# A change to a kernel

A Trainium2 kernel in raw Bass. Each change is traced through the code before it is run; then its result is given, and at the end why.

## The inputs

From the reference program:

~~~python
D_MODEL = 2048
BATCH = 1
SEQ = 256
DEPTH = 2
N_MIXERS = 4
WIDTH = D_MODEL
EPS = 1e-6
CONV_WIDTH = 31
HG_HEAD_DIM = 128
HG_HEADS = WIDTH // HG_HEAD_DIM
HG_CHUNK = 64
DA_HEAD_DIM = 128
DA_HEADS = WIDTH // (2 * DA_HEAD_DIM)
DA_V_DIM = 2 * DA_HEAD_DIM
ROPE_THETA = 500000.0
ROPE_DIM = DA_HEAD_DIM // 4
Q_BLOCK = 128
FN_GROUPS = 8
FN_GROUP_DIM = WIDTH // FN_GROUPS
N_CONV = len(range(0, DEPTH, N_MIXERS))
N_HGRN = len(range(1, DEPTH, N_MIXERS))
N_DIFF = len(range(2, DEPTH, N_MIXERS))
N_FNET = len(range(3, DEPTH, N_MIXERS))
DEPTH_2 = 1
NUM_MIXERS = 2
ATT_HEAD_DIM = 64
ATT_Q_HEADS = D_MODEL // ATT_HEAD_DIM
ATT_KV_HEADS = ATT_Q_HEADS // 8
ATT_GROUP = ATT_Q_HEADS // ATT_KV_HEADS
WINDOW = 128
ATT_BLOCK = WINDOW
ROPE_THETA_2 = 10000.0
QKV_WIDTH = (ATT_Q_HEADS + 2 * ATT_KV_HEADS) * ATT_HEAD_DIM
SSM_D_INNER = 2 * D_MODEL
SSM_HEAD_DIM = 64
SSM_HEADS = SSM_D_INNER // SSM_HEAD_DIM
SSM_GROUPS = 8
SSM_HEADS_PER_GROUP = SSM_HEADS // SSM_GROUPS
def setup_inputs(seed=0):
    out = dict(first_inputs(seed))
    for name, value in second_inputs(seed + 1).items():
        if name != "x":
            out[name + "_2"] = value
    return out
def setup_inputs(seed=0):
    import zlib
    import numpy as np
    out = dict(_drawn_inputs(seed))
    spreads = {}
    factors = {'conv_norm': 3.629,
     'conv_dw_b': 2.884,
     'conv_ln_g': 4.503,
     'conv_ln_b': 5.29,
     'hgrn_o_norm': 5.939,
     'mixer_norm_2': 8.0,
     'ffn_norm_2': 6.002,
     'attn_q_norm_2': 8.0,
     'attn_k_norm_2': 8.0,
     'attn_sinks_2': 41.104}
    for name, (base, spread) in spreads.items():
        noise = np.random.default_rng([zlib.crc32(name.encode()), seed]).standard_normal(out[name].shape)
        drawn = base * np.exp(spread * noise) if base else spread * noise
        out[name] = jnp.asarray(drawn.astype(out[name].dtype))
    for name, factor in factors.items():
        out[name] = (out[name] * factor).astype(out[name].dtype)
    return out
~~~

## The kernel

This version passes the check below. Parts that the changes do not touch are left out, as marked.

~~~python
from contextlib import ExitStack
import numpy as np
import concourse.bass as bass
from concourse import mybir
F32 = mybir.dt.float32
F32R = mybir.dt.float32r
I32 = mybir.dt.int32
ACT = mybir.ActivationFunctionType
ALU = mybir.AluOpType
AX = mybir.AxisListType
P = 128
D = 2048
S = 256
TB = S // P
KT = D // P
GC = 512
CK = 2
CPG = KT // CK
SLOTS = 4
EPS = 1e-6
TAPS = 31
PAD = TAPS // 2
VP = S + 2 * PAD + 2
HPG = GC // P
HD = 64
QH = D // HD
KVH = QH // 8
D_FF = 5632
FKT = D_FF // P
FJ = D_FF // GC
FCH = FKT // CK
LEVELS = [64, 32, 16, 8, 4, 2, 1]
TWO_PI = 2 * np.pi
LN_MIN = 2.0 ** -64
(R_DWB, R_LNG, R_LNB, R_NORM0, R_NORM1, R_NORM2, R_NORM3, R_F0, R_F1, R_B0, R_B1) = range(TAPS, TAPS + 11)
ROWS = TAPS + 11
class Phase:
    def __init__(self, iters, per_iter, chunk0, pair0, uses0, chunks=CPG, lead=0):
        self.chunk0, self.pair0, self.uses0 = chunk0, pair0, uses0
        assert iters == 1 or per_iter % 2 == 0
        self.uses_per = [sum(self.pair(k) == p for k in range(per_iter)) for p in range(2)]
        head = [(k, c) for cs in (range(chunks - 4), (chunks - 4, chunks - 3), (chunks - 2, chunks - 1))
                for k in range(lead) for c in cs]
        self.seq = head + [(k, c) for k in range(lead, per_iter) for c in range(chunks)]
        self.last = {k: i for i, (k, c) in enumerate(self.seq) if c == chunks - 1}
        self.chunks = chunks
        self.chunk1 = chunk0 + iters * len(self.seq)
        self.uses1 = [uses0[p] + iters * self.uses_per[p] for p in range(2)]
    def pair(self, k):
        return (self.pair0 + k) % 2
    def base(self, j):
        return self.chunk0 + j * len(self.seq)
    def done(self, j, k):
        return self.base(j) + self.last[k] + 1
    def use(self, j, k):
        return self.uses0[self.pair(k)] + j * self.uses_per[self.pair(k)] + k // 2
    def end(self, k):
        return self.last[k] + 1
def phases():
    out, chunk, pair, uses = {}, 0, 0, [0, 0]
    for name, iters, per, more in (
            ("conv_ab", 4, 2, {}), ("conv_z", 1, 4, {}), ("conv_out", 1, 4, {}), ("hgrn", 4, 4, {}),
            ("hgrn_z", 1, 4, {}), ("hgrn_out", 1, 4, {}), ("kv_q", 1, 5, {}), ("att_out", 1, 4, {"lead": 2}),
            ("gate_up", FJ, 2, {}), ("down", 1, 4, {"chunks": FCH})):
        out[name] = Phase(iters, per, chunk, pair, uses, **more)
        pair = out[name].pair(iters * per)
        chunk, uses = out[name].chunk1, out[name].uses1
    return out
def is_first(j):
    return isinstance(j, int) and j == 0
class Hooks(dict):
    def put(self, tick, step):
        self.setdefault(tick, []).append(step)
        return self
    def later(self, ticks):
        return Hooks({t - ticks: steps for t, steps in self.items() if t >= ticks})
    def with_(self, other):
        for t, steps in other.items():
            self.setdefault(t, []).extend(steps)
        return self
def build(nc, t, out):
    ph = phases()
    ctx = ExitStack()
    with ctx:
        def sb(stack, name, shape, dt=F32):
            return stack.enter_context(nc.sbuf_tensor(name, shape, dt))
        def sem(name):
            return ctx.enter_context(nc.semaphore(name))
# ... lines 89 to 91 left out
        x = sb(ctx, "x", [P, TB, D])
        h_hi = sb(ctx, "h_hi", [P, KT, S], F32R)
        h_lo = sb(ctx, "h_lo", [P, KT, S], F32R)
        fg = sb(ctx, "fg", [P, TB, GC])
        ident = sb(ctx, "ident", [P, P])
        feat = sb(ctx, "feat", [P, KT, ROWS])
        eps = sb(ctx, "eps", [P, 1])
        ssq = sb(ctx, "ssq", [P, TB, 4])
        rms = sb(ctx, "rms", [P, 2, TB])
        rs = sb(ctx, "rs", [P, 4, TB])
        none = sb(ctx, "none", [P, 2])
        mix = ExitStack()
        y_hi = sb(mix, "y_hi", [P, KT, S], F32R)
        ones = sb(mix, "ones", [P, P])
        lmask = sb(mix, "lmask", [P, len(LEVELS), P], I32)
        wmask = sb(mix, "wmask", [P, 3 * P])
        inv_freq = sb(mix, "inv_freq", [P, HD // 2])
        onorm = sb(mix, "onorm", [P, P])
        qkn = sb(mix, "qkn", [P, 2, HD])
        sinks = sb(mix, "sinks", [P, QH])
        posi = sb(mix, "posi", [P, TB], I32)
        lbt = sb(mix, "lbt", [P, 2, 2, KT])
        cs = sb(mix, "cs", [P, 2, TB, HD // 2])
        conv_s = ExitStack()
        y_lo = sb(conv_s, "y_lo", [P, KT, S], F32R)
        vpad = sb(conv_s, "vpad", [P, KT, VP])
        cy = sb(conv_s, "cy", [P, KT, S])
        szt = sb(conv_s, "szt", [P, KT, S])
        atok = sb(conv_s, "atok", [P, TB, GC])
        sg = sb(conv_s, "sg", [P, TB, GC])
        rows = cy[0:ROWS, 0:8, :].rearrange("p a b -> p (a b)")
        ln_std = sb(conv_s, "ln_std", [P, S])
        ln_rstd = sb(conv_s, "ln_rstd", [P, S])
        conv_s.close()
        hs = ExitStack()
        o_all = sb(hs, "o_all", [P, 4, TB, GC])
        qtok = sb(hs, "qtok", [P, TB, GC])
        aftok = sb(hs, "aftok", [P, TB, GC])
        abtok = sb(hs, "abtok", [P, TB, GC])
        vtok = sb(hs, "vtok", [P, TB, GC])
        sz = sb(hs, "sz", [P, TB, GC])
        qT = sb(hs, "qT", [P, HPG, S])
        kf = sb(hs, "kf", [P, HPG, S])
        kb = sb(hs, "kb", [P, HPG, S])
        Bc = sb(hs, "Bc", [P, HPG, S])
        Xc = sb(hs, "Xc", [P, HPG, S])
        E = sb(hs, "E", [P, 2, 2, HPG, S])
        ST = sb(hs, "ST", [P, 2, HPG, 2, P])
        ssh = sb(hs, "ssh", [P, 3, 2 * HPG])
        hs.close()
        yl2 = ExitStack()
        hy_lo = sb(yl2, "hy_lo", [P, KT, S], F32R)
        apad = sb(yl2, "apad", [P, 5, TB, GC])
# ... lines 145 to 153 left out
        PT = sb(yl2, "PT", [P, 2, 3 * P])
        rot = sb(yl2, "rot", [P, 2, 4, TB, HD // 2])
        ang = sb(yl2, "ang", [P, 3, TB, HD // 2])
        posf = sb(yl2, "posf", [P, TB])
        ast = sb(yl2, "ast", [P, 9, 16])
        yl2.close()
        mix.close()
        f_hi = sb(ctx, "f_hi", [P, FKT, S], F32R)
        f_lo = sb(ctx, "f_lo", [P, FKT, S], F32R)
        acc = ctx.enter_context(nc.psum_tensor("acc", [P, 2, TB, GC], F32))
        T = ctx.enter_context(nc.psum_tensor("T", [P, 4, 512], F32))
        T01 = T[:, 0:2, :]
        T23 = T[:, 2:4, :]
        raw_in = [sem(f"raw_in{s}") for s in range(SLOTS)]
        hi_ready, split_ready, chunk_used = sem("hi_ready"), sem("split_ready"), sem("chunk_used")
        pair_free = [sem("pair_free0"), sem("pair_free1")]
        small_in, table_in, x_in = sem("small_in"), sem("table_in"), [sem(f"x_in{k}") for k in range(4)]
        const_ready, feat_T, feat_ready = sem("const_ready"), sem("feat_T"), sem("feat_ready")
        lb_diff, lb_ready = sem("lb_diff"), sem("lb_ready")
        x_done = sem("x_done")
        n_sq, n_ms, n_std, n_rstd, n_T, n_hi, n_lo = (sem(f"norm_{s}") for s in ("sq", "ms", "std", "rstd", "T", "hi", "lo"))
        c_a, c_sg, c_v, c_T, c_pad, c_tap = (sem(f"conv_{s}") for s in ("a", "sg", "v", "T", "pad", "tap"))
        c_z, c_zT, c_zc, c_mean, c_d, c_sq, c_var, c_std, c_n, c_act, c_g, c_hi, c_lo = (
            sem(f"ln_{s}") for s in ("z", "zT", "zc", "mean", "d", "sq", "var", "std", "n", "act", "g", "hi", "lo"))
        g_raw, g_T, g_act, g_aff, g_D, g_E, g_G, g_mm, g_S = (
            sem(f"hgrn_{s}") for s in ("raw", "T", "act", "aff", "D", "E", "G", "mm", "S"))
        g_av, g_o, g_ss, g_std, g_on, g_z, g_y, g_yT, g_hi, g_lo = (
            sem(f"hgrn_{s}") for s in ("av", "o", "ss", "std", "on", "z", "y", "yT", "yhi", "ylo"))
        a_cs, a_ang, a_ev, a_sq, a_ss, a_std, a_rp, a_T, a_cp = (
            sem(f"att_{s}") for s in ("cs", "ang", "ev", "sq", "ss", "std", "rope", "T", "cp"))
        a_s, a_sm, a_m, a_p, a_sink, a_pt, a_ptc, a_o, a_y, a_yT, a_hi, a_lo = (
            sem(f"att_{s}") for s in ("s", "sm", "m", "p", "sink", "pt", "ptc", "o", "y", "yT", "yhi", "ylo"))
        f_g, f_y, f_T, f_h, f_l = (sem(f"ffn_{s}") for s in ("g", "y", "T", "hi", "lo"))
        out_ready, out_done = sem("out_ready"), sem("out_done")
        def rounded(ap):
            return ap.bitcast(F32)
        def flat(ap):
            return ap.rearrange("p a b -> p (a b)")
        def group_columns(k):
            return slice(k * GC, (k + 1) * GC)
        def slots(base, i):
            return base + i, i % SLOTS, base * (16 // SLOTS) + 16 * (i // SLOTS + 1)
        block = ctx.enter_context(nc.Block())
        @block.sync
        def _(sp):
# ... lines 199 to 201 left out
            def stream(name, j, source):
                base = ph[name].base(j)
                for i, (k, c) in enumerate(ph[name].seq):
                    n, slot, _ = slots(base, i)
                    W, col = source(k)
                    if not (isinstance(n, int) and n < SLOTS):
                        sp.wait_ge(split_ready, n - SLOTS + 1)
                    sp.dma_start(raw[:, slot, :, :], W[c * CK * P:(c + 1) * CK * P, bass.ds(col, GC)]
                                 .rearrange("(k p) n -> p k n", p=P)).then_inc(raw_in[slot], 16)
            W = t["conv_w_in"][0]
            ab = lambda j: stream("conv_ab", j, lambda k: (W, k * D + j * GC))
            ab(0)
            with sp.Fori(1, 4) as j:
                ab(j)
            stream("conv_z", 0, lambda k: (W, 2 * D + k * GC))
            stream("conv_out", 0, lambda k: (t["conv_w_out"][0], k * GC))
# ... lines 218 to 232 left out
        def _(pool):
            nc.gpsimd.memset(eps[:, :], EPS).then_inc(const_ready, 1)
            nc.gpsimd.memset(ones[:, :], 1.0 / D).then_inc(const_ready, 1)
            nc.gpsimd.memset(vpad[:, :, :], 0.0).then_inc(const_ready, 1)
        @block.tensor
        def _(pe):
            def transposes(dst, src, done):
                for q in range(4):
                    for tb in range(TB):
                        at = (q % 2) * S + tb * P
                        last = nc.tensor.transpose(dst[:, q // 2, at:at + P], src[:, tb, q * P:(q + 1) * P], ident[:, :])
                last.then_inc(done, 1)
            def stream(name, j, hi, lo, hooks=None, need=None):
                p = ph[name]
                base = p.base(j)
                for i, (k, c) in enumerate(p.seq):
                    n, slot, _ = slots(base, i)
                    if need is not None and k == 0:
                        need(c)
                    if c == 0 and not (isinstance(p.use(j, k), int) and p.use(j, k) == 0):
                        pe.wait_ge(pair_free[p.pair(k)], 2 * p.use(j, k))
                    pe.wait_ge(split_ready, n + 1)
                    for kk in range(CK):
                        for tb in range(TB):
                            kt = c * CK + kk
                            o, a = acc[:, p.pair(k), tb, :], slice(tb * P, (tb + 1) * P)
                            nc.tensor.matmul(o, hi[:, kt, a], w_hi[:, slot, kk, :], start=kt == 0, stop=False)
                            nc.tensor.matmul(o, hi[:, kt, a], w_lo[:, slot, kk, :], start=False, stop=False)
                            last = nc.tensor.matmul(o, lo[:, kt, a], w_hi[:, slot, kk, :], start=False,
                                                    stop=kt == p.chunks * CK - 1)
                    last.then_inc(chunk_used, 1)
                    for f in (hooks or {}).get(i, ()):
                        f()
            def x_turn(s, k, free=None):
                if s == 0:
                    pe.wait_ge(x_in[k], 16)
                else:
                    pe.wait_ge(x_done, 4 * (s - 1) + k + 1)
                if k and s:
                    pe.wait_ge(n_lo, 4 * s + k)
                elif k > 1:
                    pe.wait_ge(n_lo, k - 1)
                if free is not None:
                    pe.wait_ge(*free)
                transposes(T23 if s == 0 and k % 2 else T01, x[:, :, group_columns(k)], n_T)
            def x_turns(name, s, free):
                at = Hooks()
                for k in range(4):
                    at.put(ph[name].end(k) + (4 if ph[name].last[k] == ph[name].last.get(0, 0) + 2 else 2),
                           lambda k=k: x_turn(s, k, free if k == 0 else None))
                return at
            def normed(s):
                return lambda c: pe.wait_ge(n_lo, 4 * s + c // 2 + 1)
            pe.wait_ge(small_in, 16 * 11)
            for kt in range(KT):
                last = nc.tensor.transpose(T[:, 2 + kt // 8, (kt % 8) * ROWS:(kt % 8 + 1) * ROWS],
                                           rows[:, kt * P:(kt + 1) * P], ident[0:ROWS, 0:ROWS])
            last.then_inc(feat_T, 1)
            x_turn(0, 0)
            pe.wait_ge(feat_ready, 2)
            x_turn(0, 1)
            def v_turn(j):
                pe.wait_ge(c_v, j + 1)
                if not is_first(j):
                    pe.wait_ge(c_pad, 2 * j)
                transposes(T01, atok, c_T)
            def ab(j):
                if is_first(j):
                    stream("conv_ab", j, h_hi, h_lo, Hooks().put(0, lambda: x_turn(0, 2)).put(1, lambda: x_turn(0, 3)), normed(0))
                else:
                    stream("conv_ab", j, h_hi, h_lo, Hooks().put(4, lambda: v_turn(j - 1)))
            ab(0)
            with pe.Fori(1, 4) as j:
                ab(j)
            def z_turn(k):
                pe.wait_ge(c_z, k + 1)
                if k == 0:
                    pe.wait_ge(c_pad, 8)
                else:
                    pe.wait_ge(c_zc, 2 * k)
                transposes(T01, sg, c_zT)
            def mean(j):
                pe.wait_ge(c_tap, 4 * TAPS * (j + 1))
                for kt in range(4 * j, 4 * j + 4):
                    last = nc.tensor.matmul(T[:, 2, 0:S], ones[:, :], cy[:, kt, :], start=kt == 0, stop=kt == KT - 1)
                if j == 3:
                    last.then_inc(c_mean, 1)
            def variance():
                for q in range(4):
                    pe.wait_ge(c_sq, q + 1)
                    for i in range(4):
                        last = nc.tensor.matmul(T[:, 3, 0:S], ones[:, :],
                                                (atok, sg)[q % 2].rearrange("p a (b c) -> p (a b) c", c=S)[:, i, :],
                                                start=q == 0 and i == 0, stop=q == 3 and i == 3)
                    last.then_inc(c_var, 1)
            at = Hooks().put(4, lambda: v_turn(3)).put(9, lambda: mean(0)).put(10, lambda: mean(1)).put(11, lambda: mean(2))
            for k in range(3):
                at.put(8 * k + 12, lambda k=k: z_turn(k))
            stream("conv_z", 0, h_hi, h_lo, at)
            z_turn(3)
            mean(3)
            variance()
            stream("conv_out", 0, y_hi, y_lo, x_turns("conv_out", 1, (c_zc, 8)), lambda c: pe.wait_ge(c_lo, c // 2 + 1))
            def turn(j, i, src):
                pe.wait_ge(g_raw, 4 * j + i + 1)
                if i == 2:
                    pe.wait_ge(g_act, 5 * j + 1)
                elif i == 0 and not is_first(j):
                    pe.wait_ge(g_o, 2 * j)
                transposes(T23 if i == 1 else T01, src, g_T)
            def level(j, l):
                pe.wait_ge(g_G, 9 * j + l + 1)
                if l:
                    pe.wait_ge(g_S, 9 * j + l)
                e = E[:, l % 2, :, :, :]
                for h in range(HPG):
                    for b in range(2):
# ... lines 350 to 352 left out
                        q = qT[:, h, tl] if l == 1 else e[:, 1, h, tl]
                        last = nc.tensor.matmul(o, e[:, 0, h, sl], q, start=True, stop=True)
                last.then_inc(g_mm, 1)
            def av(j):
                pe.wait_ge(g_S, 9 * j + 9)
                for h in range(HPG):
                    v = lambda s: vtok[:, s, h * P:(h + 1) * P]
                    for tb in range(TB):
                        o = T[:, tb, h * P:(h + 1) * P]
                        nc.tensor.matmul(o, ST[:, 1, h, tb, :], v(tb), start=True, stop=False)
                        last = nc.tensor.matmul(o, ST[:, 0, h, 1 - tb, :], v(1 - tb), start=False, stop=True)
                last.then_inc(g_av, 1)
            def process(j):
                at = Hooks().put(0, lambda: turn(j, 0, qtok)).put(1, lambda: turn(j, 1, aftok)).put(3, lambda: turn(j, 2, abtok))
                for l in range(9):
                    at.put(10 + 2 * l, lambda l=l: level(j, l))
                return at.put(28, lambda: av(j))
            def qaai(j):
                if is_first(j):
                    stream("hgrn", j, h_hi, h_lo, x_turns("conv_out", 1, None).later(32), normed(1))
                else:
                    stream("hgrn", j, h_hi, h_lo, process(j - 1))
# ... lines 375 to 377 left out
            def gated_turn(k):
                pe.wait_ge(g_y, k + 1)
                if k:
                    pe.wait_ge(g_lo, 2 * k)
                transposes(T23, sz, g_yT)
# ... lines 383 to 388 left out
            def k_turn():
                pe.wait_ge(a_rp, 1)
                for h in range(KVH):
                    for tb in range(TB):
                        last = nc.tensor.transpose(T[:, h // 2, (h % 2) * S + tb * P:(h % 2) * S + tb * P + P],
                                                   kdup[:, tb, h, :, :].rearrange("p a b -> p (a b)"), ident[:, :])
                last.then_inc(a_T, 1)
            def q_turn(g):
                pe.wait_ge(a_rp, g + 2)
                pe.wait_ge(a_cp, 2)
                if g:
                    pe.wait_ge(a_ptc, 8 * g)
                transposes(T01, ar, a_T)
# ... lines 402 to 412 left out
            def turn_p(g, i):
                for h in (2 * i, 2 * i + 1):
# ... lines 415 to 419 left out
                    for b in range(3):
                        last = nc.tensor.transpose(T[:, h % 2, b * P:(b + 1) * P], sm[:, h, b * P:(b + 1) * P], ident[:, :])
                    last.then_inc(a_pt, 1)
            def mix_v(g, i):
                for h in (2 * i, 2 * i + 1):
                    pe.wait_ge(a_ptc, 8 * g + h + 1)
                    v = lambda tb: kvtok[:, tb, S + g * HD:S + (g + 1) * HD]
                    o = lambda tb: T[:, 2 + tb, h * HD:(h + 1) * HD]
                    nc.tensor.matmul(o(0), PT[:, h % 2, 0:P], v(0), start=True, stop=True)
                    nc.tensor.matmul(o(1), PT[:, h % 2, P:2 * P], v(0), start=True, stop=False)
                    nc.tensor.matmul(o(1), PT[:, h % 2, 2 * P:3 * P], v(1), start=False, stop=True).then_inc(a_o, 1)
            def y_turn(g):
                pe.wait_ge(a_y, g + 1)
                transposes(T23, ay, a_yT)
# ... lines 434 to 447 left out
            def f_turn(j):
                pe.wait_ge(f_y, j + 1)
                if not is_first(j):
                    pe.wait_ge(f_l, 2 * j)
                transposes(T01, fg, f_T)
            def gu(j):
                if is_first(j):
                    stream("gate_up", j, h_hi, h_lo, x_turns("att_out", 3, None).later(32), normed(3))
                else:
                    stream("gate_up", j, h_hi, h_lo, Hooks().put(3, lambda: f_turn(j - 1)))
# ... lines 458 to 463 left out
        def _(act):
            A = nc.scalar.activation
# ... lines 466 to 481 left out
            def stream(name, j, hooks=None):
                base = ph[name].base(j)
                for i in range(len(ph[name].seq)):
                    n, slot, loads = slots(base, i)
                    act.wait_ge(raw_in[slot], loads)
                    if not (isinstance(n, int) and n < SLOTS):
                        act.wait_ge(chunk_used, n - SLOTS + 1)
                    A(w_hi[:, slot, :, :], raw[:, slot, :, :], ACT.Copy).then_inc(hi_ready, 1)
                    for f in (hooks or {}).get(i, ()):
                        f()
            def evacuate(name, j, k, norm, dst, func=ACT.Copy, done=None):
                act.wait_ge(n_rstd, norm + 1)
                act.wait_ge(chunk_used, ph[name].done(j, k))
                for tb in range(TB):
                    A(dst[:, tb, :], acc[:, ph[name].pair(k), tb, :], func, scale=rs[:, norm, tb:tb + 1]).then_inc(pair_free[ph[name].pair(k)], 1)
                nc.scalar.drain().then_inc(done, 1)
            def x_hi(s, k):
                act.wait_ge(n_T, 4 * s + k + 1)
                bank = 2 * (k % 2) if s == 0 else 0
                for q in range(4):
                    kt = 4 * k + q
                    last = A(h_hi[:, kt, :], T[:, bank + q // 2, (q % 2) * S:(q % 2 + 1) * S], ACT.Copy,
                             scale=feat[:, kt, R_NORM0 + s:R_NORM0 + s + 1])
                last.then_inc(n_hi, 1)
            def x_squares(s, k):
                if s == 0:
                    act.wait_ge(x_in[k], 16)
                else:
                    act.wait_ge(x_done, 4 * (s - 1) + k + 1)
                nc.scalar.drain()
                for tb in range(TB):
                    last = A(fg[:, tb, :], x[:, tb, group_columns(k)], ACT.Square, accum_out=ssq[:, tb, k:k + 1])
                last.then_inc(n_sq, 1)
            def x_std(s):
                if s == 0:
                    act.wait_ge(const_ready, 3)
                act.wait_ge(n_ms, s + 1)
                A(rms[:, 1, :], rms[:, 0, :], ACT.Sqrt, scale=1.0 / D, bias=eps[:, 0:1]).then_inc(n_std, 1)
            def x_norm(name, s):
                at = Hooks()
                for k in range(4):
                    e = ph[name].end(k)
                    at.put(e + 3, lambda k=k: x_squares(s, k)).put(e + 4, lambda k=k: x_hi(s, k))
                return at.put(ph[name].end(3) + 5, lambda: x_std(s))
            act.wait_ge(feat_T, 1)
            for b in range(2):
                A(feat[:, 8 * b:8 * b + 8, :].rearrange("p a b -> p (a b)"), T[:, 2 + b, 0:8 * ROWS], ACT.Copy).then_inc(feat_ready, 1)
            act.wait_ge(feat_ready, 2)
            def bounds_out():
                act.wait_ge(lb_diff, 2)
                for d in range(2):
                    A(lbt[:, d, 1, :], lbt[:, d, 0, :], ACT.Sigmoid, scale=-1.0)
                    A(lbt[:, d, 0, :], lbt[:, d, 0, :], ACT.Sigmoid).then_inc(lb_ready, 1)
            def pad_copy(j):
                act.wait_ge(c_T, j + 1)
                for b in range(2):
                    A(vpad[:, bass.ds(4 * j + 2 * b, 2), PAD:PAD + S], T[:, b, :].rearrange("p (a b) -> p a b", a=2),
                      ACT.Copy).then_inc(c_pad, 1)
            def a_out(j):
                if not is_first(j):
                    act.wait_ge(c_T, j)
                evacuate("conv_ab", j, 0, 0, atok, ACT.Copy, c_a)
            def b_out(j):
                evacuate("conv_ab", j, 1, 0, sg, ACT.Sigmoid, c_sg)
            def ab(j):
                at = Hooks()
                if is_first(j):
                    for k in range(4):
                        at.put(k, lambda k=k: x_hi(0, k)).put(4 + k // 2, lambda k=k: x_squares(0, k))
                    at.put(6, lambda: x_std(0)).put(7, tables).put(12, bounds_out)
                else:
                    at.put(2, lambda: b_out(j - 1)).put(6, lambda: pad_copy(j - 1))
                stream("conv_ab", j, at.put(10, lambda: a_out(j)))
            ab(0)
            with act.Fori(1, 4) as j:
                ab(j)
            def z_out(k):
                if k:
                    act.wait_ge(c_zT, k)
                evacuate("conv_z", 0, k, 0, sg, ACT.Silu, c_z)
            def z_copy(k):
                act.wait_ge(c_zT, k + 1)
                for b in range(2):
                    A(szt[:, 4 * k + 2 * b:4 * k + 2 * b + 2, :].rearrange("p a b -> p (a b)"), T[:, b, :],
                      ACT.Copy).then_inc(c_zc, 1)
            at = Hooks().put(2, lambda: b_out(3)).put(6, lambda: pad_copy(3))
            for k in range(3):
                at.put(8 * k + 10, lambda k=k: z_out(k)).put(8 * k + 15, lambda k=k: z_copy(k))
            stream("conv_z", 0, at)
            def layer_norm():
                z_out(3)
                z_copy(3)
                for q in range(4):
                    act.wait_ge(c_d, q + 1)
                    if q >= 2:
                        act.wait_ge(c_var, q - 1)
                    A(flat((atok, sg)[q % 2]), flat(cy[:, 4 * q:4 * q + 4, :]), ACT.Square).then_inc(c_sq, 1)
                act.wait_ge(c_var, 4)
                A(ln_std[:, :], T[:, 3, 0:S], ACT.Sqrt, bias=eps[:, 0:1]).then_inc(c_std, 1)
                for q in range(2):
                    ln_act(q)
                ln_hi(0)
            def ln_act(q):
                act.wait_ge(c_n, q + 1)
                for kt in range(4 * q, 4 * q + 4):
                    last = A(cy[:, kt, :], cy[:, kt, :], ACT.Silu, scale=feat[:, kt, R_LNG:R_LNG + 1], bias=feat[:, kt, R_LNB:R_LNB + 1])
                last.then_inc(c_act, 1)
            def ln_hi(q):
                act.wait_ge(c_g, q + 1)
                A(y_hi[:, 4 * q:4 * q + 4, :], cy[:, 4 * q:4 * q + 4, :], ACT.Copy).then_inc(c_hi, 1)
            at = Hooks().put(3, layer_norm).put(4, lambda: ln_hi(1)).put(4, lambda: ln_act(2)).put(5, lambda: ln_hi(2))
            at.put(5, lambda: ln_act(3)).put(6, lambda: ln_hi(3))
            stream("conv_out", 0, at.with_(x_norm("conv_out", 1)))
            def raw_out(j, k, dst):
                if not is_first(j):
                    if k < 3:
                        act.wait_ge(g_T, 3 * (j - 1) + k + 1)
                    else:
                        act.wait_ge(g_av, j)
                evacuate("hgrn", j, k, 1, dst, ACT.Copy, g_raw)
            def q_copy(j):
                act.wait_ge(g_T, 3 * j + 1)
                if not is_first(j):
                    act.wait_ge(g_mm, 9 * j)
                A(flat(qT[:, :, :]), flat(T01), ACT.Copy).then_inc(g_act, 1)
            def gates(j, d):
                act.wait_ge(g_T, 3 * j + 2 + d)
                if not is_first(j):
                    act.wait_ge(g_on, j)
                s = Bc[:, :, :] if d == 0 else E[:, 1, 0, :, :]
                a = (T23, T01)[d]
                A(flat(s), flat(a), ACT.Sigmoid)
                A(flat((kf, kb)[d][:, :, :]), flat(a), ACT.Sigmoid, scale=-1.0).then_inc(g_act, 1)
            def ln(j, d):
                act.wait_ge(g_aff, 2 * j + d + 1)
                s = Bc[:, :, :] if d == 0 else E[:, 1, 0, :, :]
                A(flat(s), flat(s), ACT.Ln).then_inc(g_act, 1)
            def exp(j, l):
                act.wait_ge(g_D, 8 * j + max(l, 1))
                e = E[:, l % 2, :, :, :].rearrange("p a b c -> p (a b c)")
                A(e, e, ACT.Exp).then_inc(g_E, 1)
            def take(j, l):
                act.wait_ge(g_mm, 9 * j + l + 1)
                if l == 0 and not is_first(j):
                    act.wait_ge(g_av, j)
                A(ST[:, l, :, :, :].rearrange("p a b c -> p (a b c)"), flat(T01), ACT.Copy).then_inc(g_S, 1)
            def o_out(j):
                act.wait_ge(g_av, j + 1)
                A(flat(E[:, 1, 0, :, :]), flat(T01), ACT.Copy).then_inc(g_o, 1)
                A(flat(E[:, 1, 1, :, :]), flat(T01), ACT.Square).then_inc(g_o, 1)
            def o_std(j):
                act.wait_ge(g_ss, j + 1)
                A(ssh[:, 1, :], ssh[:, 0, :], ACT.Sqrt, scale=1.0 / P, bias=eps[:, 0:1]).then_inc(g_std, 1)
            def process(j):
                at = Hooks().put(3, lambda: q_copy(j)).put(4, lambda: gates(j, 0)).put(6, lambda: gates(j, 1))
                at.put(6, lambda: ln(j, 0)).put(8, lambda: ln(j, 1)).put(10, lambda: exp(j, 0))
                for l in range(2):
                    at.put(13 + 2 * l, lambda l=l: take(j, l))
                for l in range(2, 9):
                    at.put(11 + 2 * l, lambda l=l: exp(j, l))
                return at.put(30, lambda: o_out(j)).put(31, lambda: o_std(j))
            def qaai(j):
                at = x_norm("conv_out", 1).later(32) if is_first(j) else Hooks().put(0, lambda: raw_out(j - 1, 3, vtok)).with_(process(j - 1))
                for k, dst in enumerate((qtok, aftok, abtok)):
                    at.put(8 * k + 10, lambda k=k, dst=dst: raw_out(j, k, dst))
                stream("hgrn", j, at)
# ... lines 648 to 650 left out
            def hz_out(k):
                if k:
                    act.wait_ge(g_yT, k)
                evacuate("hgrn_z", 0, k, 1, sz, ACT.Silu, g_z)
            def hz_hi(k):
                act.wait_ge(g_yT, k + 1)
                for b in range(2):
                    A(flat(y_hi[:, 4 * k + 2 * b:4 * k + 2 * b + 2, :]), T[:, 2 + b, :], ACT.Copy).then_inc(g_hi, 1)
            at = Hooks().put(0, lambda: raw_out(3, 3, vtok)).with_(process(3))
            for k in range(4):
                at.put(8 * k + 10, lambda k=k: hz_out(k)).put(8 * k + 13, lambda k=k: hz_hi(k))
            stream("hgrn_z", 0, at)
            def sines():
                act.wait_ge(a_ang, 1)
                A(cs[:, 0, :, :].rearrange("p a b -> p (a b)"), ang[:, 0, :, :].rearrange("p a b -> p (a b)"), ACT.Sin)
                A(cs[:, 1, :, :].rearrange("p a b -> p (a b)"), ang[:, 1, :, :].rearrange("p a b -> p (a b)"), ACT.Sin).then_inc(a_cs, 1)
            stream("hgrn_out", 0, at.later(32).with_(x_norm("hgrn_out", 2)).put(16, sines))
            def q_out(g):
                if g >= 0:
                    act.wait_ge(a_rp, g + 1)
                src = kvtok if g < 0 else aq
                evacuate("kv_q", 0, g + 1, 2, src, ACT.Copy, a_ev)
                w = KVH * HD if g < 0 else GC
                A(asq[:, :, 0:w], src[:, :, 0:w], ACT.Square).then_inc(a_sq, 1)
            def q_std(g):
                act.wait_ge(a_ss, g + 2)
                w = 2 * KVH if g < 0 else 16
                A(ast[:, 1, 0:w], ast[:, 0, 0:w], ACT.Sqrt, scale=1.0 / HD, bias=eps[:, 0:1]).then_inc(a_std, 1)
            def qk_copy(g):
                act.wait_ge(a_T, g + 2)
                dst = kT if g < 0 else aqT
                for b in range(2):
                    A(flat(dst[:, 2 * b:2 * b + 2, :]), T[:, b, :], ACT.Copy).then_inc(a_cp, 1)
            def exps(g, h0, h1):
                act.wait_ge(a_m, g + 1)
# ... lines 686 to 692 left out
            def p_copy(g, i):
                for h in (2 * i, 2 * i + 1):
                    act.wait_ge(a_pt, 8 * g + h + 1)
                    if 8 * g + h >= 2:
                        act.wait_ge(a_o, 8 * g + h - 1)
                    A(PT[:, h % 2, :], T[:, h % 2, 0:3 * P], ACT.Copy).then_inc(a_ptc, 1)
            def y_out_hi(g):
                act.wait_ge(a_yT, g + 1)
                for b in range(2):
                    A(flat(y_hi[:, 4 * g + 2 * b:4 * g + 2 * b + 2, :]), T[:, 2 + b, :], ACT.Copy).then_inc(a_hi, 1)
            at = Hooks()
            for g in range(-1, 4):
# ... lines 705 to 721 left out
            def g_out(j):
                if not is_first(j):
                    act.wait_ge(f_T, j)
                evacuate("gate_up", j, 0, 3, fg, ACT.Silu, f_g)
            def f_hi_out(j):
                act.wait_ge(f_T, j + 1)
                for b in range(2):
                    A(f_hi[:, bass.ds(4 * j + 2 * b, 2), :], T[:, b, :].rearrange("p (a b) -> p a b", a=2),
                      ACT.Copy).then_inc(f_h, 1)
            def gu(j):
                at = x_norm("att_out", 3).later(32) if is_first(j) else Hooks().put(5, lambda: f_hi_out(j - 1))
                stream("gate_up", j, at.put(10, lambda: g_out(j)))
# ... lines 734 to 738 left out
        def _(dve):
            V = nc.vector
            TT = nc.vector.tensor_tensor
            STT = nc.vector.scalar_tensor_tensor
            def settle():
                return nc.vector.drain()
            def stream(name, j, hooks=None):
                base = ph[name].base(j)
                for i in range(len(ph[name].seq)):
                    n, slot, _ = slots(base, i)
                    dve.wait_ge(hi_ready, n + 1)
                    TT(w_lo[:, slot, :, :], raw[:, slot, :, :], rounded(w_hi[:, slot, :, :]), ALU.subtract).then_inc(split_ready, 1)
                    for f in (hooks or {}).get(i, ()):
                        f()
            def low(dst, src, hi, done):
                TT(dst, src, rounded(hi), ALU.subtract).then_inc(done, 1)
            def x_lo(s, k):
                dve.wait_ge(n_hi, 4 * s + k + 1)
                bank = 2 * (k % 2) if s == 0 else 0
                for q in range(4):
                    kt = 4 * k + q
                    last = STT(out=h_lo[:, kt, :], in0=T[:, bank + q // 2, (q % 2) * S:(q % 2 + 1) * S],
                               scalar=feat[:, kt, R_NORM0 + s:R_NORM0 + s + 1], in1=rounded(h_hi[:, kt, :]),
                               op0=ALU.mult, op1=ALU.subtract)
                last.then_inc(n_lo, 1)
            def residual(name, k):
                dve.wait_ge(chunk_used, ph[name].done(0, k))
                for tb in range(TB):
                    TT(x[:, tb, group_columns(k)], acc[:, ph[name].pair(k), tb, :], x[:, tb, group_columns(k)],
                       ALU.add).then_inc(pair_free[ph[name].pair(k)], 1)
                settle().then_inc(out_ready if name == "down" else x_done, 1)
            def x_sums(s):
                dve.wait_ge(n_sq, 4 * (s + 1))
                V.tensor_reduce(rms[:, 0, :], ssq[:, :, :], AX.X, ALU.add).then_inc(n_ms, 1)
            def x_rstd(s):
                dve.wait_ge(n_std, s + 1)
                V.reciprocal(rs[:, s, :], rms[:, 1, :]).then_inc(n_rstd, 1)
            def x_norm(name, s):
                at = Hooks()
                for k in range(4):
                    e = ph[name].end(k)
                    at.put(e + 2, lambda k=k: residual(name, k)).put(e + 5, lambda k=k: x_lo(s, k))
                return at.put(ph[name].end(3) + 4, lambda: x_sums(s)).put(ph[name].end(3) + 6, lambda: x_rstd(s))
            def v_out(j):
                dve.wait_ge(c_a, j + 1)
                dve.wait_ge(c_sg, j + 1)
                TT(atok[:, :, :], atok[:, :, :], sg[:, :, :], ALU.mult).then_inc(c_v, 1)
            def taps(j, part, parts):
                n = 4 * TAPS
                for i in range(part * n // parts, (part + 1) * n // parts):
                    tap, q = i // 4, i % 4
                    kt = bass.ds(4 * j + q, 1)
                    y, v = flat(cy[:, kt, :]), flat(vpad[:, kt, tap:tap + S])
                    w = flat(feat[:, kt, tap:tap + 1])
                    if tap == 0:
                        if i == 0:
                            dve.wait_ge(c_pad, 2 * (j + 1))
                        V.tensor_scalar(y, v, w, flat(feat[:, kt, R_DWB:R_DWB + 1]), ALU.mult, ALU.add).then_inc(c_tap, 1)
                    else:
                        dve.wait_ge(c_tap, j * n + i - 3)
                        STT(out=y, in0=v, scalar=w, in1=y, op0=ALU.mult, op1=ALU.add).then_inc(c_tap, 1)
            def bounds_in():
                for d, (r0, r1) in enumerate(((R_F0, R_F1), (R_B0, R_B1))):
                    TT(lbt[:, d, 0, :], feat[:, :, r1], feat[:, :, r0], ALU.subtract).then_inc(lb_diff, 1)
            def ab(j, oldest):
                at = Hooks()
                if is_first(j):
                    for k in range(4):
                        at.put(k, lambda k=k: x_lo(0, k))
                    at.put(5, lambda: x_sums(0)).put(6, lambda: x_rstd(0)).put(8, bounds_in)
                else:
                    at.put(3, lambda: v_out(j - 1))
                    for c in range(8):
                        if not oldest:
                            at.put(c, lambda c=c: taps(j - 2, 8 + c, 16))
                        at.put(8 + c, lambda c=c: taps(j - 1, c, 16))
                stream("conv_ab", j, at)
            dve.wait_ge(feat_ready, 2)
            ab(0, False)
            ab(1, True)
            with dve.Fori(2, 4) as j:
                ab(j, False)
            at = Hooks().put(3, lambda: v_out(3))
            for c in range(8):
                at.put(c, lambda c=c: taps(2, 8 + c, 16))
# ... lines 824 to 826 left out
            def block_of(q):
                return cy[:, 4 * q:4 * q + 4, :]
            def layer_norm():
                settle()
# ... lines 831 to 842 left out
            def ln_gate(q):
                dve.wait_ge(c_zc, 8)
                dve.wait_ge(c_act, q + 1)
                TT(block_of(q), block_of(q), szt[:, 4 * q:4 * q + 4, :], ALU.mult).then_inc(c_g, 1)
            def ln_lo(q):
                dve.wait_ge(c_hi, q + 1)
                low(y_lo[:, 4 * q:4 * q + 4, :], block_of(q), y_hi[:, 4 * q:4 * q + 4, :], c_lo)
# ... lines 850 to 866 left out
            def scans(j):
                dve.wait_ge(g_act, 5 * j + 5)
                lf = E[:, 1, 0, :, :]
                for h in range(HPG):
                    V.tensor_tensor_scan(Bc[:, h, :], Bc[:, h, :], Bc[:, h, :], 0.0, ALU.add, ALU.bypass)
                    V.tensor_tensor_scan(Xc[:, h, 1:S], lf[:, h, 0:S - 1], lf[:, h, 0:S - 1], 0.0, ALU.add, ALU.bypass)
                V.memset(Xc[:, :, 0:1], 0.0)
                settle()
            def halves(a, c):
                v = a.rearrange("p h (b two c) -> p (h b) two c", two=2, c=c)
                return v[:, :, 0, :], v[:, :, 1, :]
            def bounds(c):
                n = HPG * S // (2 * c)
                f = halves(Bc[:, :, :], c)[0][:, :, c - 1:c]
                b = halves(Xc[:, :, :], c)[1][:, :, 0:1]
                return f.to_broadcast([P, n, c]), b.to_broadcast([P, n, c])
            def width(l):
                return P if l == 0 else LEVELS[l - 2]
# ... lines 885 to 912 left out
            def take(j, l):
                settle()
                dve.wait_ge(g_mm, 9 * j + l + 1)
                ps = flat(T01)
                V.memset(none[:, :], 0.0)
                V.copy_predicated(ST[:, 1, :, :, :].rearrange("p a b c -> p (a b) c"),
                                  lmask[:, l - 2, :].unsqueeze(1).to_broadcast([P, 8, P]),
                                  ps.rearrange("p (a c) -> p a c", c=P)).then_inc(g_S, 1)
            def o_norm(j):
                dve.wait_ge(g_o, 2 * (j + 1))
                V.tensor_reduce(ssh[:, 0, :], E[:, 1, 1, :, :].rearrange("p a (b c) -> p (a b) c", c=P), AX.X, ALU.add).then_inc(g_ss, 1)
            def o_scale(j):
                dve.wait_ge(g_std, j + 1)
# ... lines 926 to 942 left out
            def qaai(j):
                stream("hgrn", j, x_norm("conv_out", 1).later(32) if is_first(j) else process(j - 1))
# ... lines 945 to 947 left out
            def gate(k):
                dve.wait_ge(g_on, k + 1)
                dve.wait_ge(g_z, k + 1)
                TT(sz[:, :, :], sz[:, :, :], o_all[:, k, :, :], ALU.mult).then_inc(g_y, 1)
            def z_lo(k):
                for b in range(2):
                    dve.wait_ge(g_hi, 2 * k + b + 1)
                    kk = slice(4 * k + 2 * b, 4 * k + 2 * b + 2)
                    low(flat(hy_lo[:, kk, :]), T[:, 2 + b, :], flat(y_hi[:, kk, :]), g_lo)
# ... lines 957 to 990 left out
            def rotations():
                dve.wait_ge(a_cs, 1)
                H2 = HD // 2
                for w in range(2):
                    for i, (f, half) in enumerate(((0, 0), (0, 1), (1, 1), (1, 0))):
                        TT(rot[:, w, i, :, :], cs[:, f, :, :],
                           qkn[:, w, half * H2:(half + 1) * H2].unsqueeze(1).to_broadcast([P, TB, H2]), ALU.mult)
                settle()
            stream("hgrn_out", 0, at.later(32).with_(x_norm("hgrn_out", 2)).put(15, angles).put(18, rotations))
            def sums(g):
                dve.wait_ge(a_sq, g + 2)
                nh = KVH if g < 0 else 8
                V.tensor_reduce(ast[:, 0, 0:TB * nh].rearrange("p (a b) -> p a b", a=TB),
                                asq[:, :, 0:nh * HD].rearrange("p a (b c) -> p a b c", c=HD), AX.X, ALU.add).then_inc(a_ss, 1)
            def rope(g):
                dve.wait_ge(a_std, g + 2)
# ... lines 1007 to 1032 left out
            def masked(g, half):
                for h in range(4 * half, 4 * half + 4):
                    dve.wait_ge(a_s, 8 * g + h + 1)
                    if g and h == 0:
                        dve.wait_ge(a_pt, 8 * g)
                    STT(out=sm[:, h, :], in0=T[:, h % 4, 0:3 * P], scalar=HD ** -0.5, in1=wmask[:, :],
                        op0=ALU.mult, op1=ALU.add).then_inc(a_sm, 1)
            def maxima(g):
                if g:
# ... lines 1042 to 1064 left out
            def y_low(g):
                for b in range(2):
                    dve.wait_ge(a_hi, 2 * g + b + 1)
                    kk = slice(4 * g + 2 * b, 4 * g + 2 * b + 2)
                    low(flat(hy_lo[:, kk, :]), T[:, 2 + b, :], flat(y_hi[:, kk, :]), a_lo)
# ... lines 1070 to 1080 left out
            def u_out(j):
                dve.wait_ge(f_g, j + 1)
                dve.wait_ge(chunk_used, ph["gate_up"].done(j, 1))
                for tb in range(TB):
                    STT(out=fg[:, tb, :], in0=acc[:, ph["gate_up"].pair(1), tb, :], scalar=rs[:, 3, tb:tb + 1], in1=fg[:, tb, :],
                        op0=ALU.mult, op1=ALU.mult).then_inc(pair_free[ph["gate_up"].pair(1)], 1)
                settle().then_inc(f_y, 1)
            def f_lo_out(j):
                for b in range(2):
                    dve.wait_ge(f_h, 2 * j + b + 1)
                    kk = bass.ds(4 * j + 2 * b, 2)
                    low(f_lo[:, kk, :], T[:, b, :].rearrange("p (a b) -> p a b", a=2), f_hi[:, kk, :], f_l)
            def gu(j):
                stream("gate_up", j, x_norm("att_out", 3).later(32) if is_first(j) else
                       Hooks().put(2, lambda: u_out(j - 1)).put(6, lambda: f_lo_out(j - 1)))
# ... lines 1096 to 1112 left out
_INS = ["x", "conv_norm", "conv_w_in", "conv_dw", "conv_dw_b", "conv_ln_g", "conv_ln_b", "conv_w_out", "hgrn_norm",
# ... lines 1114 to 1116 left out
def kernel(**inputs):
# ... lines 1118 to 1122 left out
    for name, a in given.items():
        arrays[f"in_{name}_dram"] = a
        handles[name] = nc.dram_tensor(f"in_{name}_dram", a.shape, mybir.dt.from_np(a.dtype), kind="ExternalInput").ap()
    out = nc.dram_tensor("out_0_dram", (1, S, D), F32, kind="ExternalOutput").ap()
# ... lines 1127 to 1130 left out
~~~

## The check

Each version is built for the chip and then run in the instruction-level simulator with its race detector on. The run must end, and the outputs must be finite and agree with the reference within bounds. A version can fail by a data race, a semaphore race, a deadlock, NaN or inf, wrong values, a read of memory that it has not written, or a refusal by the build. The simulator fills memory that was never written with NaN and refuses most reads of bytes that still belong to an earlier tile.

## Change 1, to the kernel above

~~~diff
--- before.py
+++ after.py
@@ -19,6 +19,10 @@
 SLOTS = 4
 EPS = 1e-6
 TAPS = 31
+PE_TAPS = 10
+DVE_TAPS = TAPS - PE_TAPS
+STEPS = DVE_TAPS + 1
+ADD_STEP = 14
 PAD = TAPS // 2
 VP = S + 2 * PAD + 2
 HPG = GC // P
@@ -113,6 +117,9 @@
         lbt = sb(mix, "lbt", [P, 2, 2, KT])
         cs = sb(mix, "cs", [P, 2, TB, HD // 2])
         conv_s = ExitStack()
+        taps_s = ExitStack()
+        diag = sb(taps_s, "diag", [P, 2, PE_TAPS, P])
+        taps_s.close()
         y_lo = sb(conv_s, "y_lo", [P, KT, S], F32R)
         vpad = sb(conv_s, "vpad", [P, KT, VP])
         cy = sb(conv_s, "cy", [P, KT, S])
@@ -173,6 +180,7 @@
         x_done = sem("x_done")
         n_sq, n_ms, n_std, n_rstd, n_T, n_hi, n_lo = (sem(f"norm_{s}") for s in ("sq", "ms", "std", "rstd", "T", "hi", "lo"))
         c_a, c_sg, c_v, c_T, c_pad, c_tap = (sem(f"conv_{s}") for s in ("a", "sg", "v", "T", "pad", "tap"))
+        c_diag, c_sums = sem("conv_diag"), sem("conv_sums")
         c_z, c_zT, c_zc, c_mean, c_d, c_sq, c_var, c_std, c_n, c_act, c_g, c_hi, c_lo = (
             sem(f"ln_{s}") for s in ("z", "zT", "zc", "mean", "d", "sq", "var", "std", "n", "act", "g", "hi", "lo"))
         g_raw, g_T, g_act, g_aff, g_D, g_E, g_G, g_mm, g_S = (
@@ -296,13 +304,31 @@
                 if not is_first(j):
                     pe.wait_ge(c_pad, 2 * j)
                 transposes(T01, atok, c_T)
+            def tap_sum(j, q):
+                if q == 0:
+                    pe.wait_ge(c_pad, 2 * (j + 1))
+                    if not is_first(j):
+                        pe.wait_ge(c_tap, 4 * STEPS * (j - 1) + 4 * (ADD_STEP + 1))
+                pe.wait_ge(c_diag, 4 * j + q + 1)
+                o = T[:, 2 + q // 2, (q % 2) * S:(q % 2 + 1) * S]
+                for i in range(PE_TAPS):
+                    tap = DVE_TAPS + i
+                    last = nc.tensor.matmul(o, diag[:, q % 2, i, :], flat(vpad[:, bass.ds(4 * j + q, 1), tap:tap + S]),
+                                            start=i == 0, stop=i == PE_TAPS - 1)
+                last.then_inc(c_sums, 1)
+            def tap_sums(j):
+                at = Hooks()
+                for q in range(4):
+                    at.put(8 + 2 * q, lambda q=q: tap_sum(j, q))
+                return at
             def ab(j):
                 if is_first(j):
                     stream("conv_ab", j, h_hi, h_lo, Hooks().put(0, lambda: x_turn(0, 2)).put(1, lambda: x_turn(0, 3)), normed(0))
                 else:
-                    stream("conv_ab", j, h_hi, h_lo, Hooks().put(4, lambda: v_turn(j - 1)))
+                    stream("conv_ab", j, h_hi, h_lo, tap_sums(j - 1).put(4, lambda: v_turn(j - 1)))
             ab(0)
-            with pe.Fori(1, 4) as j:
+            ab(1)
+            with pe.Fori(2, 4) as j:
                 ab(j)
             def z_turn(k):
                 pe.wait_ge(c_z, k + 1)
@@ -312,7 +338,7 @@
                     pe.wait_ge(c_zc, 2 * k)
                 transposes(T01, sg, c_zT)
             def mean(j):
-                pe.wait_ge(c_tap, 4 * TAPS * (j + 1))
+                pe.wait_ge(c_tap, 4 * STEPS * (j + 1) if j == 3 else 4 * (3 * STEPS + ADD_STEP + 1))
                 for kt in range(4 * j, 4 * j + 4):
                     last = nc.tensor.matmul(T[:, 2, 0:S], ones[:, :], cy[:, kt, :], start=kt == 0, stop=kt == KT - 1)
                 if j == 3:
@@ -325,7 +351,7 @@
                                                 (atok, sg)[q % 2].rearrange("p a (b c) -> p (a b) c", c=S)[:, i, :],
                                                 start=q == 0 and i == 0, stop=q == 3 and i == 3)
                     last.then_inc(c_var, 1)
-            at = Hooks().put(4, lambda: v_turn(3)).put(9, lambda: mean(0)).put(10, lambda: mean(1)).put(11, lambda: mean(2))
+            at = tap_sums(3).put(4, lambda: v_turn(3)).put(25, lambda: mean(0)).put(26, lambda: mean(1)).put(27, lambda: mean(2))
             for k in range(3):
                 at.put(8 * k + 12, lambda k=k: z_turn(k))
             stream("conv_z", 0, h_hi, h_lo, at)
@@ -537,6 +563,18 @@
                 for b in range(2):
                     A(vpad[:, bass.ds(4 * j + 2 * b, 2), PAD:PAD + S], T[:, b, :].rearrange("p (a b) -> p a b", a=2),
                       ACT.Copy).then_inc(c_pad, 1)
+            def diagonals(j, q):
+                if q >= 2 or not is_first(j):
+                    act.wait_ge(c_sums, 4 * j + q - 1)
+                for i in range(PE_TAPS):
+                    last = A(diag[:, q % 2, i, :], ident[:, :], ACT.Copy,
+                             scale=flat(feat[:, bass.ds(4 * j + q, 1), DVE_TAPS + i:DVE_TAPS + i + 1]))
+                last.then_inc(c_diag, 1)
+            def v_steps(j):
+                at = Hooks().put(2, lambda: b_out(j)).put(6, lambda: pad_copy(j))
+                for q, tick in enumerate((4, 7, 10, 12)):
+                    at.put(tick, lambda q=q: diagonals(j, q))
+                return at
             def a_out(j):
                 if not is_first(j):
                     act.wait_ge(c_T, j)
@@ -550,10 +588,11 @@
                         at.put(k, lambda k=k: x_hi(0, k)).put(4 + k // 2, lambda k=k: x_squares(0, k))
                     at.put(6, lambda: x_std(0)).put(7, tables).put(12, bounds_out)
                 else:
-                    at.put(2, lambda: b_out(j - 1)).put(6, lambda: pad_copy(j - 1))
+                    at = v_steps(j - 1)
                 stream("conv_ab", j, at.put(10, lambda: a_out(j)))
             ab(0)
-            with act.Fori(1, 4) as j:
+            ab(1)
+            with act.Fori(2, 4) as j:
                 ab(j)
             def z_out(k):
                 if k:
@@ -564,7 +603,7 @@
                 for b in range(2):
                     A(szt[:, 4 * k + 2 * b:4 * k + 2 * b + 2, :].rearrange("p a b -> p (a b)"), T[:, b, :],
                       ACT.Copy).then_inc(c_zc, 1)
-            at = Hooks().put(2, lambda: b_out(3)).put(6, lambda: pad_copy(3))
+            at = v_steps(3)
             for k in range(3):
                 at.put(8 * k + 10, lambda k=k: z_out(k)).put(8 * k + 15, lambda k=k: z_copy(k))
             stream("conv_z", 0, at)
@@ -784,18 +823,25 @@
                 dve.wait_ge(c_sg, j + 1)
                 TT(atok[:, :, :], atok[:, :, :], sg[:, :, :], ALU.mult).then_inc(c_v, 1)
             def taps(j, part, parts):
-                n = 4 * TAPS
+                n = 4 * STEPS
                 for i in range(part * n // parts, (part + 1) * n // parts):
-                    tap, q = i // 4, i % 4
+                    step, q = i // 4, i % 4
                     kt = bass.ds(4 * j + q, 1)
-                    y, v = flat(cy[:, kt, :]), flat(vpad[:, kt, tap:tap + S])
+                    y = flat(cy[:, kt, :])
+                    if i == 0:
+                        dve.wait_ge(c_pad, 2 * (j + 1))
+                    elif step:
+                        dve.wait_ge(c_tap, j * n + i - 3)
+                    if step == ADD_STEP:
+                        dve.wait_ge(c_sums, 4 * j + q + 1)
+                        TT(y, y, T[:, 2 + q // 2, (q % 2) * S:(q % 2 + 1) * S], ALU.add).then_inc(c_tap, 1)
+                        continue
+                    tap = step - (step > ADD_STEP)
+                    v = flat(vpad[:, kt, tap:tap + S])
                     w = flat(feat[:, kt, tap:tap + 1])
-                    if tap == 0:
-                        if i == 0:
-                            dve.wait_ge(c_pad, 2 * (j + 1))
+                    if step == 0:
                         V.tensor_scalar(y, v, w, flat(feat[:, kt, R_DWB:R_DWB + 1]), ALU.mult, ALU.add).then_inc(c_tap, 1)
                     else:
-                        dve.wait_ge(c_tap, j * n + i - 3)
                         STT(out=y, in0=v, scalar=w, in1=y, op0=ALU.mult, op1=ALU.add).then_inc(c_tap, 1)
             def bounds_in():
                 for d, (r0, r1) in enumerate(((R_F0, R_F1), (R_B0, R_B1))):
~~~

### Trace

1. Hunks in order.
 - Constants: `PE_TAPS` 10, `DVE_TAPS` 21, `STEPS` 22, `ADD_STEP` 14.
 - `diag` [P,2,10,P] F32 is allocated and released before `y_lo`.
 - Semaphores `c_diag` and `c_sums` are new.
 - PE: `tap_sum` and `tap_sums` write T banks 2 and 3, hooked at ticks 8, 10, 12, 14. `ab(1)` is peeled out of the loop.
 - PE: `mean` has new `c_tap` counts, and mean(0..2) move to ticks 25 to 27 of conv_z.
 - ACT: `diagonals` at ticks 4, 7, 10, 12; `ab(1)` is peeled.
 - DVE: `taps` has 22 steps, with an add from PSUM at step 14.

2. Does the tap arithmetic cover all 31 taps? Steps 0..13 take taps 0..13. Step 14 adds the PE sum. Steps 15..21 take `step - 1`, taps 14..20. PE takes `DVE_TAPS + i`, taps 21..30. Each tap is used once, and the bias enters at step 0. The diagonal matrix holds `ident` times feat per partition, so diag.T @ v is w·v per channel. The highest read of `vpad` is 30+256 = 286, and VP is 288. Values agree.

3. Where does `diag` live? It takes 2·10·128·4 = 10240 bytes at the start of the conv_s region. `y_lo` takes 16·256·4 = 16384 bytes from the same address, so `diag` lies inside `y_lo` and does not reach `vpad`. Space does not grow. The first `y_lo` write is `ln_lo(0)` on DVE. DVE has by then waited for `c_sums` up to 16 in the adds for j=3, so every PE read of `diag` is finished. The alias is ordered.

4. Are the inputs of `diagonals` written? `ident` arrives under small_in; PE waits `16 * 11`, then increments `feat_T`, which ACT waits for. `feat` is written by ACT and followed by `act.wait_ge(feat_ready, 2)`. The scale is [P,1] F32 in SBUF, a legal per-partition operand.

5. Reuse of a `diag` slot: for j=0, q=2, ACT waits `c_sums >= 1`, so sum (0,0) has left slot 0. For q=3 it waits 2. For j=1, q=0 it waits 3, so sum (0,2) is done; q=1 waits 4. For j=3, q=3 it waits 14, so sum (3,1) is done. PE waits `c_diag` 4j+q+1 before reading. Both directions are covered.

6. Can PE read `vpad` early? `pe.wait_ge(c_pad, 2 * (j + 1))` follows both pad copies of that j. The zero padding comes from the pool engine, but ACT waited `const_ready` 3 in `x_std(0)` before any pad copy, so it carries through. Later ACT pad copies write other kt rows.

7. Is there a cycle? ACT at tick 10 waits sum 0, which PE issues at tick 8 after diagonal 0 (ACT tick 4) and c_pad (ACT tick 6). ACT at tick 12 waits sum 1, from PE tick 10, which needs diagonal 1 from ACT tick 7. PE tick 12 needs ACT tick 10, and PE tick 14 needs ACT tick 12. For j≥1 PE tick 8 needs the previous adds. There, n = 88 and part 10 covers i = 55..59, run on DVE at tick 2 of that same stream. Those adds need only sums from PE's previous stream. No cycle appears. The conv_z schedule for `taps(3, ...)` lies in lines left out; mean(0) needs 4·(66+15) = 324 at PE tick 25, and DVE can run to about tick 29 by then. The printed lines cannot finish that check.

8. DVE read-after-write on `y`: step s at index i waits `j * n + i - 3`, which counts index i-4 of the same q. The add obeys it too, since the wait precedes the branch. It takes one PSUM input and one SBUF input, which is legal.

9. Banks 2 and 3 against earlier users: x turns 1 and 3 used T23, and `normed(0)` made PE wait `n_lo` up to 4 before ab(1). Across blocks, tap_sum(j,0) waits `4 * STEPS * (j - 1) + 60`, covering all four adds of the previous j. mean(0) waits 324, after the last add. Each q's group is finished before the next `start` clears the bank's bits, so accumulation is safe.

10. Within one j, can DVE read a bank while PE writes its other half? Sums q=0,1 share bank 2 and q=2,3 share bank 3, by `T[:, 2 + q // 2, (q % 2) * S:...]`. The add for q waits only `c_sums >= 4*j + q + 1`. For q=0 that alone leaves tap_sum(j,1) free, so stream order has to be examined. Take j=0: its part 10 runs in ab(2) tick 2, chunk n = 32+2 = 34. DVE has `hi_ready >= 35`. ACT had `chunk_used >= 34 - 4 + 1 = 31`, so chunks 0..30 are used. Chunk 30 is ab(1) tick 14 (16+14). PE ran sums 0, 1 and 2 at ticks 8, 10 and 12, before chunk 30. The bank 2 pair is therefore ordered before the adds at i=56 and 57.

11. Sum (0,3) is a hook at tick 14, issued after chunk 30's `last.then_inc(chunk_used, 1)`. The add at i=58 (q=2) knows only `c_sums >= 3`. It reads T[:, 3, 0:256] while PE may be writing T[:, 3, 256:512]. Is there another edge? The latest of ACT's waits on PE before hi of chunk 34 are `c_sums >= 2` in diagonals(0,3), `a_out(1)` with done = 24, and the chunk counts. DVE ticks 0 and 1 of ab(2) run parts 8 and 9 with c_tap waits only. `v_out` is at tick 3, later. Nothing orders sum (0,3) before the q=2 add. The same count holds for j=1 (chunk 50 against 46) and j=2 in conv_z tick 2.

12. Can the overlap really occur in time? PE has fp32 sums of ten 256-column matmuls on top of its stream, so it can trail by the full four chunks. Then chunk 30's release starts an ACT copy and a DVE split of 1024 elements each, about 1 µs apiece, then a few taps, while sum (0,3) runs right after chunk 30. The margin is small either way. The Trainium skill's PSUM page says a TensorE write and a VectorE access to one bank and quadrant collide even at disjoint columns, and asks for guarding by bank. The bytes themselves are disjoint, so a detector working by byte address would see nothing.

13. Weighing. Arithmetic, aliasing and slot reuse all close. The riskiest access is the q=2 add from bank 3 beside tap_sum(j,3), and no printed line orders it. It happens for j=0, 1 and 2, before any value could reach the output. It counts as a failure if banks are judged as units or the two meet in time. The forecast leans to a PSUM bank race, with a considerable chance that the version passes.

Verdict before the run: it fails with a data race (chance of passing: 48 in 100).

### Result

The version failed with a data race.

~~~text
PsumBankConflict: PSUM bank conflict (core 0): DVE READ(T) and the earlier PE WRITE(T) both use PSUM bank 7, partitions 0-31, and nothing orders them: the earlier instruction is PE instruction #468 and engine DVE is only synchronized with PE instructions through #458.
Prior Instruction I-1703 :  PE Matmult out=[dt.float32@T_set+1792:[[2048, 128], [1, 256]]] in=[dt.float32@vpad_set+894:[[4608, 128], [1, 256]], dt.float32@diag_set+2432:[[2560, 128], [1, 128]]] start_tensor_calc=False stop_tensor_calc=True tile_size=(128, 128) tile_position=(0, 0)  update:S[conv_sums]++1
Current Instruction I-11756 : DVE TensorTensor wait:S[conv_sums]>=R[DVE_tmp_11581] out=[dt.float32@cy_set:R[DVE_tmp_11559][[4096, 128], [1, 256]]] in=[dt.float32@cy_set:R[DVE_tmp_11559][[4096, 128], [1, 256]], dt.float32@T_set+1536:[[2048, 128], [1, 256]]] op=AluOpType.add  update:S[conv_tap]++1
~~~

## Trying a fix

Step 11 found it: offset 1792 is `tap_sum(0, 3)`, PE #468; offset 1536 is the q=2 add, synchronized only through #458, the last matmul of sum 2. The wait must count both sums of a bank; one line mends both pairs.

~~~diff
--- before.py
+++ after.py
@@ -834,5 +834,5 @@
                         dve.wait_ge(c_tap, j * n + i - 3)
                     if step == ADD_STEP:
-                        dve.wait_ge(c_sums, 4 * j + q + 1)
+                        dve.wait_ge(c_sums, 4 * j + 2 * (q // 2) + 2)
                         TT(y, y, T[:, 2 + q // 2, (q % 2) * S:(q % 2 + 1) * S], ALU.add).then_inc(c_tap, 1)
                         continue
~~~

The adds now wait for counts 4j+2, 4j+2, 4j+4 and 4j+4, so both sums of a bank are complete before DVE reads it; PE's next write there already waits for all four adds. The q=3 add waited for 4j+4 before, directly after q=2, so a new deadlock is unlikely. The remaining risk is the left-out schedule of `taps(3, ...)` and the layer norm, or a later fault that this one hid. Chance of passing: 88 in 100.

The patched version passed the check.

The pass confirms that the q=2 add lacked the order and that the left-out schedule causes no deadlock in the simulator; the patched version was not run on a chip. The patch cures the fault, giving up the overlap of that add with the q=3 sum. "the last matmul of sum 2" is false: #458 ends chunk 30, 24 matmuls later. "one line mends both pairs" overstates: by the counts in steps 10 and 11, bank 2 was already ordered for j=0, 1 and 2; the lines that would decide it for j=3 are left out.

## Why change 1 failed

Within a quadrant of 32 partitions, a bank of PSUM is the unit to be ordered between engines, whichever of its columns each one touches. The message states this, and the Trainium skill's PSUM page gives the reason: a TensorE write and a VectorE read that meet in time in one bank and quadrant were measured as `PSUM_COLLISION`, disjoint columns included, so a chip is exposed too (not run). Before the change the taps read and wrote SBUF only, so no add met PE in these banks.

The trace in hindsight. The forecast was right, and steps 10 and 11 decided it. The printed counts there hold: 16+14=30, and part 10 covers 55 to 59. One refinement to "knows only `c_sums >= 3`" in step 11: at n=34 the q=2 add is ordered behind chunk 30 as well as behind `c_sums >= 3`, and chunk 30 is the later of the two. The result settles the doubt in step 12: between two engines the checker orders PSUM by bank within a quadrant, not by bytes. The timing estimates there were a guess and were not needed, since the checker asks only for an order. Step 7 left the `taps(3, ...)` schedule open because its lines are left out; the patched version shows no deadlock there in the simulator.

To carry over. When a change lets one engine use one part of a PSUM bank while another engine still has accesses to make in another part of it, check that each such pair in the same quadrant is ordered, one way or the other, not only the accesses to the same columns.
